# A change to a kernel

A Trainium2 kernel in Tile for eight cores. Each change is traced through the code before it is run; then its result is given, and at the end why.

## The inputs

From the reference program:

~~~python
D_MODEL = 1024
BATCH = 1
SEQ = 1024
DEPTH = 1
GRID_W = 64
D_MIX = D_MODEL
GDN_WIDTH = D_MIX // 2
NA_WIDTH = D_MIX - GDN_WIDTH
GDN_HEAD_DIM = 128
GDN_HEADS = GDN_WIDTH // GDN_HEAD_DIM
NA_HEAD_DIM = 64
NA_HEADS = NA_WIDTH // NA_HEAD_DIM
CONV_WIDTH = 5
GDN_CHUNK = 64
GDN_CONV_CH = 3 * GDN_WIDTH
NA_WIN_R = 8
NA_WIN_C = 16
NA_QBLK_C = 16
NA_KSPAN_C = NA_QBLK_C + NA_WIN_C
D_FF = 4 * D_MODEL
DEEPNORM_ALPHA = (2 * DEPTH) ** 0.25
DEEPNORM_BETA = (8 * DEPTH) ** -0.25
LN_EPS = 1e-5
RMS_EPS = 1e-6
SPLIT_POINTS = (3 * GDN_WIDTH, 4 * GDN_WIDTH, 4 * GDN_WIDTH + 2 * GDN_HEADS, 4 * GDN_WIDTH + 4 * GDN_HEADS)
D_IN = 4 * GDN_WIDTH + 4 * GDN_HEADS + 3 * NA_WIDTH
kernel_name = "hybrid_gdn_natten_deepnorm_encoder"
_first_inputs = setup_float32
_narrow_inputs = setup_float32
~~~

The reference program's inputs, by name, type and shape, before any split over the cores:

~~~text
x: bfloat16 [1, 1024, 1024]
ln_in_g: bfloat16 [1024]
ln_in_b: bfloat16 [1024]
w_in: bfloat16 [1, 1024, 3600]
conv_w: bfloat16 [1, 5, 1536]
a_log: bfloat16 [1, 2, 4]
dt_bias: bfloat16 [1, 2, 4]
gdn_norm_g: bfloat16 [1, 128]
rpb: bfloat16 [1, 8, 15, 31]
na_norm_g: bfloat16 [1, 64]
w_out: bfloat16 [1, 1024, 1024]
ln1_g: bfloat16 [1, 1024]
ln1_b: bfloat16 [1, 1024]
w1: bfloat16 [1, 1024, 4096]
b1: bfloat16 [1, 4096]
w2: bfloat16 [1, 4096, 1024]
b2: bfloat16 [1, 1024]
ln2_g: bfloat16 [1, 1024]
ln2_b: bfloat16 [1, 1024]
~~~

## The kernel

This version passes the check below. Parts that the changes do not touch are left out, as marked.

~~~python
import math
from contextlib import ExitStack
import ml_dtypes
import numpy as np
import concourse.bass as bass
from concourse import mybir
from concourse import replica_groups as rgp
F32 = mybir.dt.float32
BF = mybir.dt.bfloat16
ACT = mybir.ActivationFunctionType
ALU = mybir.AluOpType
AX = mybir.AxisListType
# ... lines 13 to 15 left out
NT = 8
# ... lines 17 to 25 left out
def _na_valid(own_reversed):
# ... lines 27 to 30 left out
    c0 = np.clip(c - 8, 0, 48)
# ... lines 32 to 46 left out
def _consts():
    i = np.arange(128)
    eye = np.eye(128)
    perm = np.stack([eye, eye[::-1]])
    lv = np.zeros((128, 7, 128))
    for n in range(7):
        b = 1 << n
        s, c = i[:, None], i[None, :]
        lv[:, n, :] = -1.0 * ((s // (2 * b) == c // (2 * b)) & ((s // b) % 2 == 0) & ((c // b) % 2 == 1))
# ... lines 56 to 63 left out
    cb = np.concatenate([eye, np.ones((128, 128)), tri, sl, neg, eye[::-1], nw, np.full((128, 128), 1.0 / 128),
                         lv.reshape(128, 896)], axis=1)
    cf = np.concatenate([tri, sl, np.ones((128, 128)), eye[::-1]], axis=1)
# ... lines 67 to 72 left out
def kernel(tc, ins, outs):
    with ExitStack() as st:
        _body(tc, ins, outs, st)
def _body(tc, ins, outs, st):
# ... lines 77 to 85 left out
    NCB = cb.shape[1]
    ET = mybir.EngineType
    pre0 = act.preload_act_table_set("natural_log_exp_and_others")
# ... lines 89 to 91 left out
    def pl(name, side, bufs=1, stack=None, **kw):
        return (stack or st).enter_context(tc.tile_pool(name=name, bufs=bufs, side=side, **kw))
    ps = st.enter_context(tc.tile_pool(name="ps", bufs=1, space=PSUM))
    P1 = pl("persist", "left")
    WB = pl("wbuf", "left", bufs=3)
    projst, mixst, lnst = ExitStack(), ExitStack(), ExitStack()
    EA = pl("early", "left", stack=projst)
    MB = pl("mixb", "right", stack=mixst)
    LN = pl("lnin", "right", stack=lnst)
    TAGS = {"A": 2, "G": 4, "N": 1, "O": 1}
    def bank(name, dt=F32, tag="A"):
        return ps.tile([128, 512 if dt == F32 else 1024], dt, name=name, tag=tag, bufs=TAGS[tag])
    def v3(ap, c=128):
        return ap.rearrange("p (a c) -> p a c", c=c)
# ... lines 106 to 109 left out
    x = ins["x"][0]
    w_in = ins["w_in"][0]
    cbt = P1.tile([128, NCB], BF, name="cbt")
    eye, ones_b, tri_b, sl_b, neg, flip = [cbt[:, 128 * i:128 * i + 128] for i in range(6)]
    nwt = cbt[:, 768:1024]
    mean_b = cbt[:, 1024:1152]
    lvm = cbt[:, 1152:2048]
    cft = P1.tile([128, 512], F32, name="cft")
    tri, sl, ones_f, flip_f = [cft[:, 128 * i:128 * i + 128] for i in range(4)]
    pm = P1.tile([128, 128], BF, name="pm")
    rowsA = P1.tile([16, 128], BF, name="rowsA")
    rowsC = P1.tile([15, 128], BF, name="rowsC")
    rows = P1.tile([NROW, 128], BF, name="rows")
    perm_rows = P1.tile([15, 15], BF, name="perm_rows")
    al2 = P1.tile([128, 16], BF, name="al2")
    WQ, WK, WV, WNQ, WNK, WNV, WAB = [128 * i for i in range(7)]
    wraw = EA.tile([128, 8, 784], BF, name="wraw")
    spq = [None]
    in_manual = [False]
    def after(ins, other):
        tc.add_manual_dep(ins.ins, other.ins.name, mybir.DependencyInfo(mybir.DependencyClass.Sync, mybir.DependencyReason.DATA), reason="order of loads")
    def spd(out, in_):
        if spq[0] is None or in_manual[0]:
            spq[0] = sp.dma_start(out=out, in_=in_)
        else:
            with tc.issue_after(spq[0].ins):
                spq[0] = sp.dma_start(out=out, in_=in_)
# ... lines 137 to 143 stand in the diff
    bmask = EA.tile([128, 3, 384], BF, name="bmask")
    strip = nc.dram_tensor("rp_strip", [2 * RL1], BF)
    dj = nc.dram_tensor("rp_cols", [2, 3, 16, 19, 32], BF)
    Zt = [[MB.tile([128, 4, 128], BF, name=f"Z{n}_{h}") for h in range(2)] for n in range(1, 7)]
    wlt = [[MB.tile([128, 4, 128], BF, name=f"wl{n}_{h}") for h in range(2)] for n in range(1, 7)]
    eye4 = eye.unsqueeze(1).to_broadcast([128, 4, 128])
    def const(name, v):
        t = P1.tile([128, 1], F32, name=name)
# ... lines 152 to 155 left out
    def early_loads():
        act.dma_start(out=cbt[:, 0:1152], in_=h_cb[:, 0:1152])
        act.dma_start(out=rowsA[0:8, :], in_=ins["ln_in_g"].rearrange("(k p) -> k p", p=128))
        act.dma_start(out=rowsA[8:16, :], in_=ins["ln_in_b"].rearrange("(k p) -> k p", p=128))
        act.dma_start(out=al2[:, 0:8], in_=ins["a_log"].rearrange("a b c -> (a b c)").partition_broadcast(128))
        act.dma_start(out=al2[:, 8:16], in_=ins["dt_bias"].rearrange("a b c -> (a b c)").partition_broadcast(128))
# ... lines 162 to 173 left out
        spd(cbt[:, 1152:NCB], h_cb[:, 1152:NCB])
# ... lines 175 to 178 left out
        spd(wz[:], w_in[:, 1536:2048].rearrange("(k p) f -> p k f", p=128))
    def vec_dmas():
        for s in (1, 2, 0):
            pool.dma_start(out=rowsC[5 * s:5 * s + 5, :], in_=ins["conv_w"][0, :, bass.ds(hd * 128 + s * 512, 128)])
        pool.dma_start(out=perm_rows[:], in_=h_rp[bass.ds(dr, 1)].rearrange("a p f -> (a p) f"))
        src = ins["rpb"].rearrange("l h r c -> l h (r c)")[0, bass.ds(hd * 2, 2), :]
        pool.dma_start(out=v3(rps[:], RL1)[:, 0:2, PAD:PAD + 465], in_=src.unsqueeze(0))
        pool.dma_start(out=rows[0:1, :], in_=ins["gdn_norm_g"][:, :])
    def vec_dmas2():
        pool.dma_start(out=rows[1:33, :], in_=ins["b1"][0].rearrange("(k p) -> k p", p=128))
        pool.dma_start(out=rows[33:34, 0:64], in_=ins["na_norm_g"][:, :])
        pool.dma_start(out=rows[33:34, 64:128], in_=ins["na_norm_g"][:, :])
        pool.dma_start(out=rows[34:42, :], in_=ins["ln1_g"][0].rearrange("(k p) -> k p", p=128))
        pool.dma_start(out=rows[42:50, :], in_=ins["ln1_b"][0].rearrange("(k p) -> k p", p=128))
    def flip_rpb():
        r4 = v3(rps[:], RL1)
# ... lines 195 to 202 left out
    def bias_dmas():
        dj0 = dj[:]
        for h in range(2):
            for ti in range(3):
                bias_last.append(spd(bias[:, h * 3 + ti, :], bass.AP(dj0.tensor, (h * 3 + ti) * 16 * 608, [[32, 8], [608, 16], [1, 384]])))
# ... lines 208 to 217 left out
    cols = P1.tile([128, 65], F32, name="cols")
    colsb = P1.tile([128, 15], BF, name="colsb")
    cols1a = P1.tile([128, 16], F32, name="cols1a")
    dg = EA.tile([128, 15, 128], BF, name="dg")
    def taps():
        pcols = bank("pcols", tag="N")
        pe.matmul(pcols[:, 0:15], lhsT=rowsC[:], rhs=perm_rows[:], start=True, stop=True)
        dve.tensor_copy(out=colsb[:], in_=pcols[:, 0:15])
        for s in (1, 2, 0):
            pool.tensor_tensor(out=dg[:, 5 * s:5 * s + 5, :], in0=eye.unsqueeze(1).to_broadcast([128, 5, 128]),
                               in1=colsb[:, 5 * s:5 * s + 5].unsqueeze(2).to_broadcast([128, 5, 128]), op=ALU.mult)
    def other_cols():
        pcols = bank("pcols2", tag="N")
        pe.matmul(pcols[:, 0:NROW], lhsT=rows[:], rhs=eye[0:NROW, 0:NROW], start=True, stop=True)
        dve.tensor_copy(out=cols[:, 15:65], in_=pcols[:, 0:NROW])
        dve.tensor_scalar(out=cols1a[:], in0=cols[:, 49:65], scalar1=ALPHA, scalar2=None, op0=ALU.mult)
    colsA = P1.tile([128, 16], F32, name="colsA")
    xT = EA.tile([128, 8, 768], BF, name="xT")
    mvs, rss, pts = {}, {}, {}
    def ln_stats(i):
# ... lines 238 to 249 left out
        act.activation(out=rs[:], in_=mv[:, 1:2], func=ACT.Ln, bias=epsln[:])
        act.activation(out=rs[:], in_=rs[:], func=ACT.Exp, scale=-0.5)
        mvs[i], rss[i] = mv, rs
    def ln_stats_act(i):
        mv = LN.tile([128, 2], F32, name=f"mv{i}")
        rs = LN.tile([128, 1], F32, name=f"rs{i}")
        jk = LN.tile([128, D], BF, name="jk", tag="jk", bufs=1)
        act.activation(out=jk[:], in_=xt[i][:], func=ACT.Copy, scale=-1.0 / D, accum_out=mv[:, 0:1])
        act.activation(out=jk[:], in_=xt[i][:], func=ACT.Square, bias=mv[:, 0:1], accum_out=mv[:, 1:2])
        act.activation(out=rs[:], in_=mv[:, 1:2], func=ACT.Ln, scale=1.0 / D, bias=epsln[:])
        act.activation(out=rs[:], in_=rs[:], func=ACT.Exp, scale=-0.5)
# ... lines 261 to 269 stand in the diff
        w = 512 if gp == 0 else 256
        per = 2 if gp == 0 else 4
        for k in range(8):
            o = (k % per) * w + a * 128
            pe.transpose(pts[gp][k // per][:, o:o + 128], xn[:, k * 128:(k + 1) * 128], pm[:])
    def ln_evac(gp, k, on_act):
# ... lines 276 to 279 left out
        if on_act:
            act.activation(out=o, in_=src, func=ACT.Identity, scale=colsA[:, k:k + 1], bias=colsA[:, 8 + k:9 + k])
        else:
            dve.tensor_scalar(out=o, in0=src, scalar1=colsA[:, k:k + 1], scalar2=colsA[:, 8 + k:9 + k], op0=ALU.mult, op1=ALU.add)
    def proj(off, lo, n, tag="A"):
        p = bank("pj", tag=tag)
# ... lines 286 to 288 left out
    hx = [EA.tile([128, 516], BF, name=f"hx{s}") for s in range(3)]
# ... lines 290 to 292 left out
    abx = P1.tile([128, 4, 16], F32, name="abx")
    ext = P1.tile([128, 4, 16], F32, name="ext")
    gbt = P1.tile([128, 4, 16], F32, name="gbt")
    nea = P1.tile([128, 8], F32, name="nea")
    gbo = P1.tile([128, 2, 4], F32, name="gbo")
    absel = P1.tile([128, 4, 2], F32, name="absel")
    absnd = P1.tile([128, 4, 2], F32, name="absnd")
    abrcv = P1.tile([128, 4, 2], F32, name="abrcv")
    SEC = (WQ, WK, WV)
    def ab_prep():
        act.activation(out=nea[:], in_=al2[:, 0:8], func=ACT.Exp)
    def ab_proj():
        p = bank("pab", tag="O")
# ... lines 306 to 308 left out
        pab = v3(p[:, 0:64], 16)
        dve.tensor_tensor(out=abx[:, :, 0:8], in0=pab[:, :, 0:8], in1=al2[:, 8:16].unsqueeze(1).to_broadcast([128, 4, 8]), op=ALU.add)
        dve.tensor_scalar(out=ext[:, :, 8:16], in0=pab[:, :, 8:16], scalar1=-1.0, scalar2=80.0, op0=ALU.mult, op1=ALU.min)
        dve.scalar_tensor_tensor(out=ext[:, :, 0:8], in0=abx[:, :, 0:8], scalar=-1.0, in1=abx[:, :, 0:8], op0=ALU.mult, op1=ALU.min)
    def ab_act():
        act.activation(out=ext[:], in_=ext[:], func=ACT.Exp)
        act.activation(out=abx[:, :, 8:16], in_=ext[:, :, 0:8], func=ACT.Ln, bias=1.0)
    def ab_fin():
# ... lines 317 to 319 left out
        dve.scalar_tensor_tensor(out=gbt[:, :, 0:8], in0=gbt[:, :, 0:8], scalar=-1.0, in1=nea[:].unsqueeze(1).to_broadcast([128, 4, 8]), op0=ALU.mult, op1=ALU.mult)
# ... lines 321 to 323 left out
        for e in range(2):
            dve.tensor_copy(out=gbo[:, e, :], in_=gbt[:, :, bass.ds(pid + 8 * e, 1)].rearrange("p a b -> p (a b)"))
    def ab_flip():
        p = bank("pabf", tag="O")
        pe.matmul(p[:, 0:8], lhsT=flip_f, rhs=absel[:].rearrange("p a b -> p (a b)"), start=True, stop=True)
        dve.tensor_copy(out=absnd[:], in_=v3(p[:, 0:8], 2)[:, ::-1, :])
    def section_proj(s):
        p = proj(SEC[s], 0, 512, tag="G")
        if s == 1:
            dve.tensor_copy(out=hx[s][:, 2:514], in_=p[:])
        else:
            act.copy(out=hx[s][:, 2:514], in_=p[:])
    xh2 = EA.tile([128, 8, 2], BF, name="xh2")
    def halo_x():
        for m in range(2):
            o = xh2[:, 4 * m:4 * m + 4, :]
            g_, b_ = [colsA[:, c + 4 * m:c + 4 * m + 4].unsqueeze(2).to_broadcast([128, 4, 2]) for c in (0, 8)]
            t = EA.tile([128, 4, 2], F32, name=f"xh2f{m}")
            dve.tensor_tensor(out=t[:], in0=v3(pts[1][m][:], 256)[:, :, 0:2], in1=g_, op=ALU.mult)
            dve.tensor_tensor(out=o, in0=t[:], in1=b_, op=ALU.add)
    def halos():
        p = bank("phalo", tag="N")
# ... lines 346 to 351 left out
    def section_conv(s):
        p = bank("pconv", tag="G")
        for tap in range(5):
            pe.matmul(p[:], lhsT=dg[:, 5 * s + tap, :], rhs=hx[s][:, tap:tap + 512], start=(tap == 0), stop=(tap == 4))
        act.activation(out=own[s][:], in_=p[:], func=ACT.Silu)
        silu[s] = dve.tensor_copy(out=snd[s][:], in_=own[s][:, ::-1])
    GBL = {}
    def sm(name, n=4, dt=F32):
        return P1.tile([128, n], dt, name=name)
    bet, exs, ngc, Es, egs = {}, {}, {}, {}, {}
    gtm = [[MB.tile([128, 4, 128], BF, name=f"gt{h}{m}", tag=f"gt{m}", bufs=1) for m in range(2)] for h in range(2)]
    def gates0(h, g, beta):
        ghb, glo = sm(f"ghb{h}", 4, BF), sm(f"glo{h}")
        first = dve.tensor_copy(out=ghb[:], in_=g)
        dve.tensor_tensor(out=glo[:], in0=g, in1=ghb[:], op=ALU.subtract)
# ... lines 367 to 376 stand in the diff
        pgc = bank("pgc", tag="O")
        pe.matmul(pgc[:, 0:4], lhsT=tri, rhs=g, start=True, stop=True)
        pe.matmul(pgc[:, 4:8], lhsT=sl, rhs=g, start=True, stop=True)
        pe.matmul(pgc[:, 8:12], lhsT=ones_f, rhs=g, start=True, stop=True)
        ex, negc = sm(f"ex{h}", 12), sm(f"negc{h}")
        E_, eg = MB.tile([128, 4, 128], BF, name=f"E{h}"), MB.tile([128, 4, 128], BF, name=f"eg{h}")
        gh, gl = v2(gtm[h][0][:]), v2(gtm[h][1][:])
        p = bank("pdt", tag="G")
        pe.matmul(p[:], lhsT=sl_b, rhs=gh, start=True, stop=False)
        pe.matmul(p[:], lhsT=sl_b, rhs=gl, start=False, stop=False)
        pe.matmul(v3(p[:]), lhsT=eye, rhs=neg.unsqueeze(1).to_broadcast([128, 4, 128]), start=False, stop=True)
        act.activation(out=ex[:], in_=pgc[:, 0:12], func=ACT.Exp)
        act.activation(out=v2(E_[:]), in_=p[:], func=ACT.Exp)
        p = bank("pgb", tag="G")
        pe.matmul(p[:], lhsT=ones_b, rhs=gh, start=True, stop=False)
        pe.matmul(p[:], lhsT=ones_b, rhs=gl, start=False, stop=True)
        last = act.activation(out=v2(eg[:]), in_=p[:], func=ACT.Exp)
        dve.tensor_scalar(out=negc[:], in0=ex[:, 0:4], scalar1=-1.0, scalar2=None, op0=ALU.mult)
        exs[h], ngc[h], Es[h], egs[h] = ex, negc, E_, eg
        return last
    OWN = P1.tile([128, 8, 128], BF, name="OWN")
    xaT = P1.tile([128, 8, 128], BF, name="xaT")
    zs = P1.tile([128, 512], BF, name="zs")
# ... lines 400 to 411 stand in the diff
        return own[s][:] if h == 0 else rcv[s][:]
    ss = P1.tile([128, 16], F32, name="ss")
    bp, kds, rinv = sm("bp", 8), sm("kds", 8), sm("rinv", 8)
    rk = sm("rk", 8)
    sqs = {}
    def sumsq_a(s, h):
        sq = sqs[s, h] = MB.tile([128, 512], BF, name="sq", tag="sq", bufs=2)
        dve.tensor_tensor(out=sq[:], in0=hs_(s, h), in1=hs_(s, h), op=ALU.mult)
    def sumsq_b(s, h, col):
        sq = sqs[s, h]
        p = bank("pss", tag="N")
        for i in range(4):
            pe.matmul(p[:, i:i + 1], lhsT=sq[:, i * 128:(i + 1) * 128], rhs=ones_b[:, 0:1], start=True, stop=True)
        dve.tensor_scalar(out=ss[:, col:col + 4], in0=p[:, 0:4], scalar1=RMS_EPS if s == 1 else 0.0, scalar2=None, op0=ALU.add)
    def sumsq(s, h, col):
        sumsq_a(s, h)
        sumsq_b(s, h, col)
# ... lines 429 to 435 stand in the diff
        p = pkk[h] = bank("pkk", tag="G")
        for i in range(4):
            pe.matmul(p[:, i * 128:(i + 1) * 128], lhsT=ch(1, 4 * h + i), rhs=ch(1, 4 * h + i), start=True, stop=True)
    vT = MB.tile([128, 12, 64], BF, name="vT")
    def na_v():
        p = proj(WNV, 0, 512, tag="G")
        act.copy(out=v2(vT[:, 0:8, :]), in_=p[:])
# ... lines 443 to 448 left out
    if True:
# ... lines 450 to 456 left out
        pcolA = bank("pcolA", tag="A")
        pe.matmul(pcolA[:, 0:16], lhsT=rowsA[:], rhs=eye[0:16, 0:16], start=True, stop=True)
        dummy = bank("dummy", tag="O")
        def warm(n):
            for _ in range(n):
                pe.matmul(dummy[:], lhsT=eye, rhs=cbt[:, 0:512], start=True, stop=True)
        warm(8)
# ... lines 464 to 466 left out
        ln_apply(0)
        warm(2)
        ln_stats_act(2)
        ln_stats(3)
        ln_apply(1)
        warm(3)
        ln_stats(4)
        ln_apply(2)
        ln_apply(3)
        flip_rpb()
        taps()
        warm(1)
# ... lines 479 to 489 left out
        act.preload_act_table_set("silu_and_others")
        ln_apply(4)
        halo_x()
        ab_fin()
        section_proj(0)
        ab_flip()
# ... lines 496 to 512 stand in the diff
        return rgp.CoreAddress.from_physical(dst), rgp.get_dma_mask_from_physical(src, dst)
    with tc.collective(replica_groups=GROUPS, shared_outs=[abrcv[:]] + [r_[:] for r_ in rcv], sems=4, stream="pair", alternate_barrier_sems=True) as cc:
        cnt = None
        for arm in tc.SwitchCoreId([ET.Pool], n=128):
# ... lines 517 to 520 left out
            cc.remote_dma(abrcv[:], absnd[:], remote_sem=cc.sems[3], **kw)
            for s in (1, 2, 0):
                cc.remote_dma(rcv[s][:], snd[s][:], remote_sem=cc.sems[s], **kw)
        cc.wait_inc(cc.sems[3], cnt, acquire=[abrcv[:]])
        for s in (1, 2, 0):
            cc.wait_inc(cc.sems[s], cnt, acquire=[rcv[s][:]])
    rcvd = P1.tile([128, 1], BF, name="rcvd")
    wout = P1.tile([128, 8, 1024], BF, name="wout")
    w1v = ins["w1"][0].rearrange("(k p) f -> p k f", p=128)
    w2v = ins["w2"][0].rearrange("(k p) f -> p k f", p=128)
    w1c, w2c = [], []
    def load_w(P, which, c):
        if which == 1:
            t = P.tile([128, 8, 512], BF, name=f"w1c{c}", tag="wc")
            spd(t[:], w1v[:, :, c * 512:(c + 1) * 512])
            w1c.append(t)
        else:
# ... lines 538 to 543 stand in the diff
        return GB.tile([128, 4, 128], BF, name=name, **kw)
    def lev(n):
        return lvm[:, n * 128:(n + 1) * 128].unsqueeze(1).to_broadcast([128, 4, 128])
    def pp(ap, n):
        return ap.rearrange("p (i m b) -> p i m b", i=4, b=1 << n)
# ... lines 549 to 551 left out
    kd = [t1k(f"kd{h}") for h in range(2)]
    pq = [t1k(f"pq{h}") for h in range(2)]
    qd = [t1k(f"qd{h}") for h in range(2)]
    igl = [t1k(f"igl{h}") for h in range(2)]
    MT = [t1k(f"MT{h}") for h in range(2)]
    QP = [t1k(f"QP{h}") for h in range(2)]
    r = [GB.tile([128, 4, 256], BF, name=f"r{h}") for h in range(2)]
    uw = [GB.tile([128, 4, 256], BF, name=f"uw{h}") for h in range(2)]
    def start_wt(h):
        p = pkk[h]
        for i in range(4):
            dve.scalar_tensor_tensor(out=wt[h][:, i, :], in0=p[:, i * 128:(i + 1) * 128], scalar=bp[:, 4 * h + i:4 * h + i + 1],
                                     in1=Es[h][:, i, :], op0=ALU.mult, op1=ALU.mult)
        dve.tensor_tensor(out=XT[h][:], in0=wt[h][:], in1=lev(0), op=ALU.mult)
        dve.tensor_tensor(out=XT[h][:], in0=XT[h][:], in1=eye4, op=ALU.add)
        for n in range(1, 7):
            e = dve if n in (1, 2) else pool
            e.tensor_tensor(out=part(wlt[n - 1][h][:], n, 1), in0=part(wt[h][:], n, 1), in1=part(lev(n), n, 1), op=ALU.mult)
    def start_x(h):
        p = bank("pxt", BF, tag="G")
        for i in range(4):
            pe.transpose(p[:, i * 128:(i + 1) * 128], XT[h][:, i, :], eye)
        act.copy(out=X[h][:], in_=v3(p[:, 0:512]))
    def lz(n, h):
        Z = Zt[n - 1][h]
        p = bank("pZ", tag="G")
        pe.matmul(pp(p[:, 0:256], n), lhsT=eye, rhs=part(eye4, n, 0), start=True, stop=False)
        for i in range(4):
            pe.matmul(p[:, i * 64:(i + 1) * 64].rearrange("p (m b) -> p m b", b=1 << n), lhsT=wlt[n - 1][h][:, i, :], rhs=part(X[h][:], n, 0)[:, i], start=False, stop=(i == 3))
        act.copy(out=part(Z[:], n, 0), in_=pp(p[:, 0:256], n))
    def lx(n, h):
        Z = Zt[n - 1][h]
        if n < 6:
            px = bank("pX", tag="G")
# ... lines 586 to 588 left out
        p = bank("pXT", tag="G")
        for i in range(4):
            pe.matmul(p[:, i * 64:(i + 1) * 64].rearrange("p (m b) -> p m b", b=1 << n), lhsT=Z[:, i, :], rhs=part(XT[h][:], n, 1)[:, i], start=True, stop=True)
        act.copy(out=part(XT[h][:], n, 1), in_=pp(p[:, 0:256], n))
    def keys(h):
        c4 = slice(4 * h, 4 * h + 4)
        dve.tensor_tensor(out=kds[:, c4], in0=bp[:, c4], in1=exs[h][:, 4:8], op=ALU.mult)
        act.activation(out=rk[:, c4], in_=ss[:, c4], func=ACT.Ln)
        act.activation(out=rinv[:, c4], in_=rk[:, c4], func=ACT.Exp, scale=0.5)
        p = bank("pkt", BF)
        p2 = bank("pvt", BF)
        for i in range(4):
            pe.transpose(p[:, i * 128:(i + 1) * 128], ch(1, 4 * h + i), eye)
        for i in range(4):
            pe.transpose(p2[:, i * 128:(i + 1) * 128], ch(2, 4 * h + i), eye)
        dve.tensor_tensor(out=r[h][:, :, 128:256], in0=v3(p[:, 0:512]), in1=bc(ngc[h][:]), op=ALU.mult)
        for i in range(4):
            act.activation(out=r[h][:, i, 0:128], in_=p2[:, i * 128:(i + 1) * 128], func=ACT.Copy, scale=rinv[:, 4 * h + i:4 * h + i + 1])
        dve.tensor_tensor(out=kd[h][:], in0=v3(p[:, 0:512]), in1=bc(kds[:, c4]), op=ALU.mult)
    def queries(h):
        p = bank("pkq", tag="G")
        for i in range(4):
            pe.matmul(p[:, i * 128:(i + 1) * 128], lhsT=ch(1, 4 * h + i), rhs=ch(0, 4 * h + i), start=True, stop=True)
        for i in range(4):
            dve.scalar_tensor_tensor(out=pq[h][:, i, :], in0=p[:, i * 128:(i + 1) * 128], scalar=bp[:, 4 * h + i:4 * h + i + 1],
                                     in1=Es[h][:, i, :], op0=ALU.mult, op1=ALU.mult)
        pool.tensor_tensor(out=v2(qd[h][:]), in0=hs_(0, h), in1=v2(egs[h][:]), op=ALU.mult)
        pool.tensor_tensor(out=igl[h][:], in0=eye4, in1=bc(exs[h][:, 8:12]), op=ALU.mult)
    def fin_uw(h):
        for i2 in range(2):
            p = bank("puw", tag="G")
            for a in range(2):
# ... lines 621 to 630 stand in the diff
            pe.matmul(p[:, i * 128:(i + 1) * 128], lhsT=uw[h][:, i, 128:256], rhs=kd[h][:, i, :], start=True, stop=True)
        dve.tensor_tensor(out=MT[h][:], in0=v3(p[:]), in1=igl[h][:], op=ALU.add)
        p = bank("pQ", tag="G")
        for i in range(4):
            pe.matmul(p[:, i * 128:(i + 1) * 128], lhsT=uw[h][:, i, 128:256], rhs=pq[h][:, i, :], start=True, stop=True)
        dve.tensor_tensor(out=QP[h][:], in0=v3(p[:]), in1=qd[h][:], op=ALU.add)
    SGW = 132
    sg = GB.tile([128, 8, SGW], BF, name="sg")
    nas = GB.tile([128, 8, 128], BF, name="nas")
# ... lines 640 to 665 stand in the diff
    vx = MB.tile([128, 12, 256], BF, name="vx")
    ona = GB.tile([128, 512], BF, name="ona")
    onav = v3(ona[:], 64)
    def na_bias():
        for h in range(2):
            for ti in range(3):
                pool.tensor_tensor(out=bias[:, 3 * h + ti, :], in0=bias[:, 3 * h + ti, :], in1=bmask[:, ti, :], op=ALU.add)
    def na_k():
        p = proj(WNK, 0, 512, tag="G")
        act.copy(out=v2(nk[:, 0:8, :]), in_=p[:])
    def na_q():
        p = proj(WNQ, 0, 512)
        act.activation(out=nq[:].rearrange("p j (r c) -> p r j c", c=16), in_=p[:].rearrange("p (r j c) -> p r j c", j=4, c=16), func=ACT.Copy, scale=0.125)
    def na_k2():
        p = proj(WNK, 512, 256)
        act.copy(out=v2(nk[:, 8:12, :]), in_=p[:, 0:256])
    def na_v2():
        p = proj(WNV, 512, 256)
        act.copy(out=v2(vT[:, 8:12, :]), in_=p[:, 0:256])
# ... lines 685 to 688 left out
    def na_vx():
        pool.memset(vx[:, :, 64:192], 1.0)
        for b0, nb in ((0, 8), (8, 4)):
            p = bank("pvx", BF)
            for b in range(nb):
                pe.transpose(p[:, b * 128:(b + 1) * 128], vblk[:, (b0 + b) // 4, (b0 + b) % 4, :], eye)
            pv = v3(p[:, 0:nb * 128])
            cp = act.copy
            cp(out=vx[:, b0:b0 + nb, 0:64], in_=pv[:, :, 0:64])
            cp(out=vx[:, b0:b0 + nb, 192:256], in_=pv[:, :, 64:128])
    po_ = {}
    prs, prts = {}, {}
    def na_sc(s):
        h, j = s // 4, s % 4
        hp = slice(64 * h, 64 * h + 64)
        p = bank("psc", tag="A")
        ti = (0, 1, 1, 2)[j]
        pe.matmul(p[:, 0:384], lhsT=flip, rhs=bias[:, h * 3 + ti, :], start=True, stop=False)
        pe.matmul(p[:, 0:384], lhsT=nq[hp, j, :], rhs=nk[hp, :, SPANS[j]:SPANS[j] + 32], start=False, stop=True)
        nm = GB.tile([128, 1], F32, name="nm", tag="nm", bufs=4)
        dve.tensor_reduce(out=nm[:], in_=p[:, 0:384], axis=AX.X, op=ALU.max, negate=True)
        pr = prs[s] = GB.tile([128, 384], BF, name="pr", tag="pr", bufs=2)
        act.activation(out=pr[:], in_=p[:, 0:384], func=ACT.Exp, bias=nm[:])
    def na_tr(s):
        pr = prs[s]
        pt = bank("ppt", BF, tag="N")
        for b in range(3):
            pe.transpose(pt[:, b * 128:(b + 1) * 128], pr[:, b * 128:(b + 1) * 128], eye)
        prt = prts[s] = GB.tile([128, 384], BF, name="prt", tag="prt", bufs=4)
        dve.tensor_copy(out=prt[:], in_=pt[:, 0:384])
    def na_pv(s):
        h, j = s // 4, s % 4
        if j == 0:
            po_[h] = bank("pno", tag="O")
        po, prt = po_[h], prts[s]
        for b in range(3):
            pe.matmul(po[:, j * 128:(j + 1) * 128], lhsT=vx[:, b * 4 + j, 128 * h:128 * h + 128], rhs=prt[:, b * 128:(b + 1) * 128], start=(b == 0), stop=(b == 2))
    def na_step(s):
        if s < 8:
            na_sc(s)
        if 0 <= s - 1 < 8:
# ... lines 730 to 766 stand in the diff
        lx(1, 0)
        na_q()
        lz(1, 1)
        sumsq_a(0, 0)
        na_v2()
        lx(1, 1)
        na_vblk()
        lz(2, 0)
        na_k2()
        sumsq_b(0, 0, 8)
        lz(2, 1)
        lx(2, 0)
        keys(0)
        lx(2, 1)
        sumsq_a(0, 1)
# ... lines 782 to 787 stand in the diff
    WB2 = pl("wbuf2", "left", bufs=5, reuse_waits="tile")
    if True:
        for c in range(3, 8):
            load_w(WB2, 1, c)
        lz(3, 1)
# ... lines 793 to 795 left out
        lz(4, 0)
        queries(0)
        na_step(0)
        lz(4, 1)
# ... lines 800 to 802 left out
        lz(5, 0)
        queries(1)
        na_step(2)
        lz(5, 1)
        lx(5, 0)
        na_step(3)
        lx(5, 1)
        lz(6, 0)
# ... lines 811 to 837 stand in the diff
        with tc.collective(replica_groups=GROUPS, shared_outs=[dst[:]], sems=1) as cc:
            (recv,) = cc.sems
            inc = cc.remote_dma_broadcast_einops(dst[:], src[:], remote_sem=recv, rearrange="R P S F -> S P R F")
            cc.wait_inc(recv, inc, acquire=[dst[:]])
    rna = P1.tile([128, 8, 128], BF, name="rna")
    rg = P1.tile([128, 8, SGW], BF, name="rg")
# ... lines 844 to 851 stand in the diff
    LB = pl("late", "right", reuse_waits="tile")
    WB3 = pl("wbuf3", "right", bufs=5, reuse_waits="tile")
    g2b = LB.tile([128, D], BF, name="g2b")
    b2b = LB.tile([128, D], BF, name="b2b")
# ... lines 856 to 868 stand in the diff
    for i in range(4):
        dve.tensor_scalar(out=dgs[:, i, :], in0=eye, scalar1=ssc[:, i:i + 1], scalar2=None, op0=ALU.mult)
# ... lines 871 to 877 stand in the diff
    orn = LB.tile([128, 512], F32, name="orn")
# ... lines 879 to 885 stand in the diff
    for hf in range(2):
        for kk in range(4):
            pe.matmul(pm1[hf][:, kk * 128:(kk + 1) * 128], lhsT=xaT[:, 4 * hf + kk, :], rhs=eye, start=(kk == 0), stop=False)
    for hf in range(2):
        for m in range(4):
            pe.matmul(pm1[hf][:], lhsT=og[:, m * 128:(m + 1) * 128], rhs=wout[:, m, hf * 512:(hf + 1) * 512], start=False, stop=False)
    for hf in range(2):
        for m in range(4):
            pe.matmul(pm1[hf][:], lhsT=ont[:, m, :], rhs=wout[:, 4 + m, hf * 512:(hf + 1) * 512], start=False, stop=(m == 3))
    def norm_stats(banks, nm):
        bs = LB.tile([128, 2, 6], F32, name=f"bs{nm}")
        mv = LB.tile([128, 2], F32, name=f"mv{nm}")
        rs = LB.tile([128, 1], F32, name=f"rs{nm}")
        for hf in range(2):
            dve.bn_stats(out=bs[:, hf, :], in_=banks[hf][:])
        dve.bn_aggr(out=mv[:], in_=bs[:])
        act.activation(out=rs[:], in_=mv[:, 1:2], func=ACT.Ln, bias=epsln[:])
        act.activation(out=rs[:], in_=rs[:], func=ACT.Exp, scale=-0.5)
        return mv, rs
    mv1, rs1 = norm_stats(pm1, "1")
    xh = LB.tile([128, D], BF, name="xh")
    nmr = LB.tile([128, 1], F32, name="nmr")
    dve.tensor_scalar(out=nmr[:], in0=mv1[:, 0:1], scalar1=rs1[:], scalar2=-1.0, op0=ALU.mult, op1=ALU.mult)
    dve.tensor_scalar(out=xh[:, 0:512], in0=pm1[0][:], scalar1=mv1[:, 0:1], scalar2=rs1[:], op0=ALU.subtract, op1=ALU.mult)
    act.activation(out=xh[:, 512:1024], in_=pm1[1][:], func=ACT.Identity, scale=rs1[:], bias=nmr[:])
    x1T = LB.tile([128, 8, 128], BF, name="x1T")
    x1a = LB.tile([128, 8, 128], BF, name="x1a")
    px = [bank("px1", BF), bank("px2", BF)]
    for k in (0, 4, 1, 5, 2, 6, 3, 7):
        pe.transpose(px[k // 4][:, (k % 4) * 128:(k % 4) * 128 + 128], xh[:, k * 128:(k + 1) * 128], pm[:])
    for k in (0, 4, 1, 5, 2, 6, 3, 7):
        src = px[k // 4][:, (k % 4) * 128:(k % 4) * 128 + 128]
        if k >= 4:
            act.activation(out=x1T[:, k, :], in_=src, func=ACT.Identity, scale=cols[:, 49 + k:50 + k], bias=cols[:, 57 + k:58 + k])
        else:
            dve.tensor_scalar(out=x1T[:, k, :], in0=src, scalar1=cols[:, 49 + k:50 + k], scalar2=cols[:, 57 + k:58 + k], op0=ALU.mult, op1=ALU.add)
    dve.tensor_scalar(out=x1a[:], in0=x1T[:], scalar1=ALPHA, scalar2=None, op0=ALU.mult)
    hT = LB.tile([128, 32, 128], BF, name="hT")
    for c in range(8):
        p = bank("pf1", tag="G")
        rl = LB.tile([128, 512], F32, name="rl", tag="rl", bufs=3)
# ... lines 927 to 929 left out
        for f in range(4):
            fs = slice(f * 128, (f + 1) * 128)
            act.activation(out=rl[:, fs], in_=p[:, fs], func=ACT.Relu, bias=cols[:, 16 + 4 * c + f:17 + 4 * c + f])
        dve.tensor_tensor(out=hT[:, 4 * c:4 * c + 4, :].rearrange("p a c -> p (a c)"), in0=rl[:], in1=rl[:], op=ALU.mult)
    pm2 = [bank("pm2a", tag="O"), bank("pm2b", tag="N")]
    for hf in range(2):
        pe.matmul(pm2[hf][:], lhsT=ones_b[0:1, :], rhs=b2r[0:1, hf * 512:(hf + 1) * 512], start=True, stop=False)
        for kk in range(4):
            pe.matmul(pm2[hf][:, kk * 128:(kk + 1) * 128], lhsT=x1a[:, 4 * hf + kk, :], rhs=eye, start=False, stop=False)
# ... lines 939 to 944 left out
    for hf in range(2):
        hs = slice(hf * 512, (hf + 1) * 512)
        dve.scalar_tensor_tensor(out=yt[:, hs], in0=pm2[hf][:], scalar=mv2[:, 0:1], in1=g2b[:, hs], op0=ALU.subtract, op1=ALU.mult)
        dve.scalar_tensor_tensor(out=fin[:, hs], in0=yt[:, hs], scalar=rs2[:], in1=b2b[:, hs], op0=ALU.mult, op1=ALU.add)
    al = LB.tile([128, 8, D], BF, name="al")
    with tc.collective(replica_groups=GROUPS, shared_outs=[al[:]], sems=2, stream="gather", alternate_barrier_sems=True) as cc:
        cnts = {}
        for arm in tc.SwitchCoreId([ET.Pool], n=128):
# ... lines 953 to 955 left out
            for hf in range(2):
                hs = slice(hf * 512, (hf + 1) * 512)
                cc.remote_dma(al[:, me, hs], fin[:, hs], remote_sem=cc.sems[hf], pid=to.pnc, routing_id=to.rid, dma_engine_mask=mask)
        with tc.If(pid == 0):
            for hf in range(2):
                hs = slice(hf * 512, (hf + 1) * 512)
# ... lines 962 to 964 left out
~~~

## The check

Each version is built for the chip and then run in the instruction-level simulator with its race detector on. The run must end, and the outputs must be finite and agree with the reference within bounds. A version can fail by a data race, a semaphore race, a deadlock, NaN or inf, wrong values, a read of memory that it has not written, or a refusal by the build. The simulator fills memory that was never written with NaN and refuses most reads of bytes that still belong to an earlier tile. Tile gives a tile its slot at its first write; tiles of one tag take their slots in the order in which the code first writes them, while other ready work may be reordered; a deadlock over slots is found when the kernel is built.

## Change 1, to the kernel above

~~~diff
--- before.py
+++ after.py
@@ -137,7 +137,7 @@
         return spq[0]
     def wcol(dst, off, width=128):
         spd(wraw[:, :, dst:dst + width], w_in[:, bass.ds(off, width)].rearrange("(k p) f -> p k f", p=128))
-    wz = P1.tile([128, 8, 512], BF, name="wz")
+    wz = EA.tile([128, 8, 512], BF, name="wz")
     xt = [LN.tile([128, D], BF, name=f"xt{i}") for i in range(6)]
     rps = LN.tile([1, 4 * RL1], BF, name="rps")
     bias = MB.tile([128, 6, 384], BF, name="bias")
@@ -261,9 +261,16 @@
         mvs[i], rss[i] = mv, rs
         negated.add(i)
     negated = set()
-    def ln_apply(i):
+    def ln_apply_a(i):
         xn = LN.tile([128, D], BF, name="xn", tag="xn", bufs=4)
         dve.tensor_scalar(out=xn[:], in0=xt[i][:], scalar1=mvs[i][:, 0:1], scalar2=rss[i][:], op0=ALU.add if i in negated else ALU.subtract, op1=ALU.mult)
+        xns[i] = xn
+    xns = {}
+    def ln_apply(i):
+        ln_apply_a(i)
+        ln_apply_t(i)
+    def ln_apply_t(i):
+        xn = xns[i]
         gp, a = i // 4, i % 4
         if a == 0:
             pts[gp] = [bank(f"pt{gp}{m}", BF, tag=tg) for m, tg in enumerate("GGGG" if gp == 0 else "AA")]
@@ -367,10 +374,7 @@
         for i in range(4):
             dve.tensor_scalar(out=gtm[h][0][:, i, :], in0=tri_b, scalar1=g[:, i:i + 1], scalar2=None, op0=ALU.mult)
         for i in range(4):
-            if i < 2:
-                act.activation(out=gtm[h][1][:, i, :], in_=tri_b, func=ACT.Copy, scale=glo[:, i:i + 1])
-            else:
-                dve.tensor_scalar(out=gtm[h][1][:, i, :], in0=tri_b, scalar1=glo[:, i:i + 1], scalar2=None, op0=ALU.mult)
+            dve.tensor_scalar(out=gtm[h][1][:, i, :], in0=tri_b, scalar1=glo[:, i:i + 1], scalar2=None, op0=ALU.mult)
         bet[h] = beta
         return first
     def gates1(h, g):
@@ -400,12 +404,22 @@
     def own_tokens():
         own_tile = nc.s_assert_within(hd + dr * (3 - hd * 2), 0, 3)
         pool.tensor_copy(out=OWN[:], in_=xT[:].rearrange("p k (a c) -> p k a c", c=128)[:, :, bass.ds(own_tile, 1), :].rearrange("p k a c -> p k (a c)"))
-    def gate():
-        pz = bank("pz", tag="O")
+    zc = P1.tile([128, 512], F32, name="zc")
+    ze = P1.tile([128, 512], F32, name="ze")
+    def gate_mm():
+        pz = bank("pz", tag="G")
         for e in range(4):
             for k in range(8):
                 pe.matmul(pz[:, e * 128:(e + 1) * 128], lhsT=wz[:, k, e * 128:(e + 1) * 128], rhs=OWN[:, k, :], start=(k == 0), stop=(k == 7))
-        return act.activation(out=zs[:], in_=pz[:], func=ACT.Silu)
+        act.copy(out=zc[:], in_=pz[:])
+        pool.tensor_scalar(out=ze[:], in0=zc[:], scalar1=-80.0, scalar2=None, op0=ALU.max)
+    def gate_act(m):
+        if m == 0:
+            act.activation(out=ze[:], in_=ze[:], func=ACT.Exp, scale=-1.0)
+        elif m == 1:
+            act.activation(out=ze[:], in_=ze[:], func=ACT.Ln, bias=1.0)
+        else:
+            act.activation(out=ze[:], in_=ze[:], func=ACT.Exp, scale=-1.0)
     def ch(s, n):
         return own[s][:, n * 128:(n + 1) * 128] if n < 4 else rcv[s][:, (n - 4) * 128:(n - 3) * 128]
     def hs_(s, h):
@@ -429,7 +443,6 @@
     pkk = {}
     def start_a(h):
         c4 = slice(4 * h, 4 * h + 4)
-        sumsq(1, h, 4 * h)
         dve.reciprocal(out=bp[:, c4], in_=ss[:, c4])
         dve.tensor_tensor(out=bp[:, c4], in0=bp[:, c4], in1=bet[h], op=ALU.mult)
     def start_kk(h):
@@ -496,17 +509,13 @@
         halos()
         ln_stats(5)
         section_conv(1)
+        gates0(0, gbo[:, 0, :], gbo[:, 1, :])
         section_conv(2)
+        sumsq_a(1, 0)
         section_conv(0)
-        ln_apply(5)
-        gates0(0, gbo[:, 0, :], gbo[:, 1, :])
         dj_dmas()
         bias_dmas()
         pre2 = act.preload_act_table_set("natural_log_exp_and_others")
-        gates1(0, gbo[:, 0, :])
-        start_a(0)
-        start_kk(0)
-        na_v()
     def peer_of(arm, rank):
         src = rgp.logical_to_physical_core_id(arm.logical)
         dst = rgp.logical_to_physical_core_id(arm.logical - arm.logical % 8 + rank)
@@ -538,6 +547,20 @@
             t = P.tile([128, 4, 1024], BF, name=f"w2c{c}", tag="wc")
             spd(t[:], w2v[:, 4 * c:4 * c + 4, :])
             w2c.append(t)
+    gb1 = [abrcv[:, :, e:e + 1].rearrange("p a b -> p (a b)") for e in range(2)]
+    gates0(1, gb1[0], gb1[1])
+    sumsq_a(1, 1)
+    gates1(0, gbo[:, 0, :])
+    sumsq_b(1, 0, 0)
+    start_kk(0)
+    start_a(0)
+    gates1(1, gb1[0])
+    sumsq_b(1, 1, 4)
+    start_kk(1)
+    start_a(1)
+    gate_mm()
+    ln_apply_a(5)
+    ln_apply_t(5)
     lnst.close()
     GB = pl("gdn", "right", stack=mixst, reuse_waits="tile")
     def t1k(name, **kw):
@@ -621,10 +644,7 @@
                 i = 2 * i2 + a
                 pe.matmul(p[:, a * 256:(a + 1) * 256], lhsT=XT[h][:, i, :], rhs=r[h][:, i, :], start=True, stop=True)
             o = uw[h][:, 2 * i2:2 * i2 + 2, :]
-            if i2 == 0:
-                dve.tensor_copy(out=o, in_=v3(p[:], 256))
-            else:
-                act.copy(out=o, in_=v3(p[:], 256))
+            act.copy(out=o, in_=v3(p[:], 256))
     def fin_mq(h):
         p = bank("pM", tag="G")
         for i in range(4):
@@ -640,26 +660,27 @@
     def slot(n):
         return bass.ds(dr * (7 - 2 * n) + n, 1)
     scan = {"S": None}
-    def scan_half(h):
-        pS, pO = [bank("pSa", tag="G"), bank("pSb", tag="G")], [bank("poa", tag="G"), bank("pob", tag="G")]
-        for i in range(4):
-            n = 4 * h + i
-            c = slice((i // 2) * 128, (i // 2) * 128 + 128)
-            pSn, pon = pS[i % 2], pO[i % 2]
-            S = scan["S"]
-            if n < NT - 1:
-                pe.matmul(pSn[:, c], lhsT=kd[h][:, i, :], rhs=uw[h][:, i, 0:128], start=True, stop=(n == 0))
-                if n > 0:
-                    pe.matmul(pSn[:, c], lhsT=MT[h][:, i, :], rhs=S[:], start=False, stop=True)
-            pe.matmul(pon[:, c], lhsT=uw[h][:, i, 0:128], rhs=pq[h][:, i, :], start=True, stop=(n == 0))
+    def scan_chunk(n):
+        h, i = n // 4, n % 4
+        if i == 0:
+            scan["b"] = [bank("pSa", tag="G"), bank("pSb", tag="G")], [bank("poa", tag="G"), bank("pob", tag="G")]
+        pS, pO = scan["b"]
+        c = slice((i // 2) * 128, (i // 2) * 128 + 128)
+        pSn, pon = pS[i % 2], pO[i % 2]
+        S = scan["S"]
+        if n < NT - 1:
+            pe.matmul(pSn[:, c], lhsT=kd[h][:, i, :], rhs=uw[h][:, i, 0:128], start=True, stop=(n == 0))
             if n > 0:
-                pe.matmul(pon[:, c], lhsT=S[:], rhs=QP[h][:, i, :], start=False, stop=True)
-            if n < NT - 1:
-                S = GB.tile([128, 128], BF, name="S", tag="S", bufs=3)
-                act.copy(out=S[:], in_=pSn[:, c])
-                scan["S"] = S
-            o = sg[:, slot(n), 0:128].rearrange("p a c -> p (a c)")
-            dve.tensor_copy(out=o if n < 4 else o[:, ::-1], in_=pon[:, c])
+                pe.matmul(pSn[:, c], lhsT=MT[h][:, i, :], rhs=S[:], start=False, stop=True)
+        pe.matmul(pon[:, c], lhsT=uw[h][:, i, 0:128], rhs=pq[h][:, i, :], start=True, stop=(n == 0))
+        if n > 0:
+            pe.matmul(pon[:, c], lhsT=S[:], rhs=QP[h][:, i, :], start=False, stop=True)
+        if n < NT - 1:
+            S = GB.tile([128, 128], BF, name="S", tag="S", bufs=3)
+            act.copy(out=S[:], in_=pSn[:, c])
+            scan["S"] = S
+        o = sg[:, slot(n), 0:128].rearrange("p a c -> p (a c)")
+        dve.tensor_copy(out=o if n < 4 else o[:, ::-1], in_=pon[:, c])
     nq = MB.tile([128, 4, 128], BF, name="nq")
     nk = MB.tile([128, 12, 64], BF, name="nk")
     vblk = MB.tile([128, 3, 4, 128], BF, name="vblk")
@@ -730,37 +751,41 @@
             na_tr(s - 1)
         for d in {2: (0,), 3: (1,), 4: (2,), 5: (3,), 8: (4, 5), 9: (6,), 10: (7,)}.get(s, ()):
             na_pv(d)
-    def na_norm(h):
-        hp = slice(64 * h, 64 * h + 64)
+    lnn = {}
+    def na_norm_a(h, c0, c1):
         po = po_[h]
         sqn = GB.tile([128, 512], BF, name="sqn", tag="sqn", bufs=1)
-        act.activation(out=sqn[:], in_=po[:], func=ACT.Square)
+        act.activation(out=sqn[:, c0:c1], in_=po[:, c0:c1], func=ACT.Square)
+        lnn[h, c0] = sqn
+    def na_norm_b(h, c0, c1):
+        hp = slice(64 * h, 64 * h + 64)
+        sqn = lnn[h, c0]
         pn = bank("pns", tag="N")
-        pe.matmul(pn[:], lhsT=nwt[:, 128 * h:128 * h + 128], rhs=sqn[:], start=True, stop=True)
-        ln_ = GB.tile([128, 512], F32, name="ln_", tag="ln_", bufs=1)
-        act.activation(out=ln_[hp, :], in_=pn[hp, :], func=ACT.Ln)
-        act.activation(out=ln_[hp, :], in_=ln_[hp, :], func=ACT.Exp, scale=-0.5)
-        for j in range(4):
-            js = slice(j * 128, (j + 1) * 128)
-            dve.scalar_tensor_tensor(out=onav[hp, :, 16 * j:16 * j + 16], in0=v3(po[hp, js], 16),
-                                     scalar=cols[hp, 48:49], in1=v3(ln_[hp, js], 16), op0=ALU.mult, op1=ALU.mult)
-    gb1 = [abrcv[:, :, e:e + 1].rearrange("p a b -> p (a b)") for e in range(2)]
+        pe.matmul(pn[:, c0:c1], lhsT=nwt[:, 128 * h:128 * h + 128], rhs=sqn[:, c0:c1], start=True, stop=True)
+        if c0 == 0:
+            lnn[h] = GB.tile([128, 512], F32, name="ln_", tag="ln_", bufs=1)
+        ln_ = lnn[h]
+        act.activation(out=ln_[hp, c0:c1], in_=pn[hp, c0:c1], func=ACT.Ln)
+        act.activation(out=ln_[hp, c0:c1], in_=ln_[hp, c0:c1], func=ACT.Exp, scale=-0.5)
+    def na_norm_c(h):
+        hp = slice(64 * h, 64 * h + 64)
+        pv, lv = [t[hp, :].rearrange("p (j r c) -> p r j c", j=4, c=16) for t in (po_[h], lnn[h])]
+        for r_ in range(8):
+            o = nas[hp, slot(r_ // 2), 64 * (r_ % 2):64 * (r_ % 2) + 64].rearrange("p a (j c) -> p (a j) c", j=4)
+            dve.scalar_tensor_tensor(out=o, in0=pv[:, r_], scalar=cols[hp, 48:49], in1=lv[:, r_], op0=ALU.mult, op1=ALU.mult)
     if True:
-        gates0(1, gb1[0], gb1[1])
-        gates1(1, gb1[0])
         start_wt(0)
-        start_a(1)
         start_x(0)
-        start_kk(1)
+        start_wt(1)
+        na_v()
         arrived = dve.tensor_copy(out=rcvd[:], in_=rcv[0][:, 0:1])
         spd(wout[:], ins["w_out"][0].rearrange("(k p) f -> p k f", p=128))
         after(spq[0], arrived)
         for c in range(3):
             load_w(WB, 1, c)
-        na_k()
-        start_wt(1)
         lz(1, 0)
         start_x(1)
+        na_k()
         for k in range(4):
             ln_evac(1, k, False)
             ln_evac(1, 4 + k, True)
@@ -782,6 +807,10 @@
         lz(3, 0)
         na_vx()
         sumsq_b(0, 1, 12)
+        pool.memset(sg[:, :, 128:SGW], 0.0)
+        pool.memset(nas[:], 0.0)
+        for n in range(NT):
+            pool.tensor_copy(out=sg[:, slot(n), 128:129].rearrange("p a c -> p (a c)"), in_=ss[:, 8 + n:9 + n])
         other_cols()
         na_bias()
     projst.close()
@@ -811,27 +840,34 @@
         na_step(4)
         lz(6, 1)
         lx(6, 0)
+        fin_uw(0)
         na_step(5)
         lx(6, 1)
-        fin_uw(0)
-        na_norm(0)
+        fin_mq(0)
+        fin_uw(1)
         na_step(6)
-        fin_uw(1)
-        fin_mq(0)
+        na_norm_a(0, 0, 512)
+        gate_act(0)
+        scan_chunk(0)
+        fin_mq(1)
+        scan_chunk(1)
         na_step(7)
-        fin_mq(1)
-        pool.memset(sg[:, :, 128:SGW], 0.0)
-        pool.memset(nas[:], 0.0)
-        for n in range(NT):
-            pool.tensor_copy(out=sg[:, slot(n), 128:129].rearrange("p a c -> p (a c)"), in_=ss[:, 8 + n:9 + n])
-        scan_half(0)
+        scan_chunk(2)
+        na_norm_b(0, 0, 512)
+        scan_chunk(3)
+        na_norm_c(0)
+        scan_chunk(4)
         na_step(8)
+        scan_chunk(5)
         na_step(9)
+        scan_chunk(6)
         na_step(10)
-        scan_half(1)
-        na_norm(1)
-        for n in range(4):
-            pool.tensor_copy(out=nas[:, slot(n), :].rearrange("p a c -> p (a c)"), in_=ona[:, n * 128:(n + 1) * 128])
+        scan_chunk(7)
+        na_norm_a(1, 0, 512)
+        na_norm_b(1, 0, 512)
+        na_norm_c(1)
+        gate_act(1)
+        gate_act(2)
     reg.close()
     in_manual[0] = False
     def a2a(dst, src):
@@ -844,8 +880,7 @@
     a2a(rg, sg)
     a2a(rna, nas)
     dve.tensor_scalar(out=xaT[:], in0=OWN[:], scalar1=ALPHA, scalar2=None, op0=ALU.mult)
-    with tc.issue_after(gate().ins):
-        act.preload_act_table_set("natural_log_exp_and_others")
+    dve.scalar_tensor_tensor(out=zs[:], in0=zc[:], scalar=cols[:, 15:16], in1=ze[:], op0=ALU.mult, op1=ALU.mult)
     ont = P1.tile([128, 4, 128], BF, name="ont")
     got = dve.tensor_copy(out=ont[:], in_=rna[:, bass.ds(dr * 4, 4), :])
     mixst.close()
@@ -856,13 +891,18 @@
     b2r = LB.tile([1, D], BF, name="b2r")
     for c in range(5):
         load_w(WB3, 2, c)
-        if c == 1:
+        if c == 0:
             after(spq[0], got)
     spd(g2b[:], ins["ln2_g"][0].partition_broadcast(128))
     spd(b2b[:], ins["ln2_b"][0].partition_broadcast(128))
     spd(b2r[:], ins["b2"][:, :])
     for c in range(5, 8):
         load_w(WB, 2, c)
+    def warm_after(n, ins):
+        with tc.issue_after(ins.ins):
+            d = bank("warm", tag="A")
+            for _ in range(n):
+                pe.matmul(d[:], lhsT=eye, rhs=cbt[:, 0:512], start=True, stop=True)
     dgs = LB.tile([128, 4, 128], BF, name="dgs")
     ssc = LB.tile([128, 4], F32, name="ssc")
     dve.tensor_scalar(out=ssc[:], in0=rg[:, 0:4, 128:129].rearrange("p a c -> p (a c)"), scalar1=128.0 * RMS_EPS, scalar2=None, op0=ALU.mult)
@@ -871,7 +911,7 @@
     osum = LB.tile([128, 4, 128], F32, name="osum")
     dve.tensor_tensor(out=osum[:], in0=rg[:, 0:4, 0:128], in1=rg[:, 4:8, 0:128], op=ALU.add)
     osq = LB.tile([128, 512], BF, name="osq")
-    act.activation(out=osq[:], in_=osum[:].rearrange("p a c -> p (a c)"), func=ACT.Square)
+    osq_i = act.activation(out=osq[:], in_=osum[:].rearrange("p a c -> p (a c)"), func=ACT.Square)
     p = bank("pos")
     pe.matmul(p[:], lhsT=ones_b, rhs=dgs[:].rearrange("p a c -> p (a c)"), start=True, stop=False)
     pe.matmul(p[:], lhsT=mean_b, rhs=osq[:], start=False, stop=True)
@@ -879,7 +919,7 @@
     act.activation(out=orn[:], in_=p[:], func=ACT.Ln, bias=epso[:])
     act.activation(out=orn[:], in_=orn[:], func=ACT.Exp, scale=-0.5)
     ozg = LB.tile([128, 512], F32, name="ozg")
-    dve.scalar_tensor_tensor(out=ozg[:], in0=osum[:].rearrange("p a c -> p (a c)"), scalar=cols[:, 15:16], in1=zs[:], op0=ALU.mult, op1=ALU.mult)
+    dve.tensor_tensor(out=ozg[:], in0=osum[:].rearrange("p a c -> p (a c)"), in1=zs[:], op=ALU.mult)
     og = LB.tile([128, 512], BF, name="og")
     dve.tensor_tensor(out=og[:], in0=ozg[:], in1=orn[:], op=ALU.mult)
     pm1 = [bank("pm1a", tag="O"), bank("pm1b", tag="N")]
~~~

### Trace

1. Hunks in order.
- `wz` moves from `P1` to `EA`.
- `ln_apply` splits into `_a` and `_t`, joined by `xns`.
- `gates0` builds the `glo` half on the Vector engine only.
- `gate` becomes `gate_mm` (tag G, new `zc` and `ze`) plus `gate_act`.
- `start_a` loses `sumsq`.
- The first part is reordered. `gates1`, `start_kk`, `start_a`, `gate_mm` and `ln_apply(5)` now follow the collective.
- `fin_uw` copies on ScalarE only.
- `scan_half` becomes `scan_chunk`, and `na_norm` becomes a/b/c, writing `nas` directly.
- `na_v`, `na_k` and the fills of `sg` and `nas` move.
- The tail order changes. `zs` is now a product, the `after` moves to `c == 0`, and `warm_after` and `osq_i` are defined without use.

2. `wz` lifetime. Writer: `spd(wz[:], ...)` in `early_loads`. Only reader: `gate_mm`, called before `lnst.close()` and so before `projst.close()`. `WB2` reuses that space with `reuse_waits="tile"`, so its loads wait on the matmuls.

3. Space, in bytes per partition, while `EA` and `GB` are both open.
- `P1`: about 40,064, with `zc` and `ze` adding 4,096.
- `WB`: 24,576.
- `EA`: 12,544 + 2,304 + 3,840 + 12,288 + 3,168 + 96 + 8,192 = 42,432.
- `MB`: 24,576 + 4,608 + 2,048 + 4,096 + 2,048 + 1,536 + 1,024 + 1,536 + 3,072 + 6,144 + 9,216 = 59,904, with `own`, `snd`, `rcv` taken as nine 1,024-byte tiles.
- `GB`: about 40,384, counting `ona`, which is now never written.
The sum is about 207,360 against roughly 212,992 usable (the Trainium skill's SBUF page gives about 208 KiB on trn2). The tiles at the left-out lines 549 to 551 and 290 to 292 are estimates, so the total is not exact. It fits with about 5.5 KiB. In the late phase `P1` is 4 KiB smaller than before.

4. `gtm`: does the new order cycle? Both heads share tags `gt0` and `gt1` with `bufs=1`. `gates0(1, ...)` now stands before `gates1(0, ...)`, so the write of `gtm[1][0]` waits for the last reader of `gtm[0][0]`. That reader is the pair of matmuls in `gates1(0)` over `gh` into `pdt` and `pgb`. Do those need `gates0(1)`? `pdt` needs a G bank; the earlier ones (`pconv`, three times) are emptied by Silu. The matmul operands are `sl_b`, `gh`, `gl` and `eye`, all written by `gates0(0)` or constants. `pgc` needs the O bank, emptied by the `absnd` copy of `ab_flip`. `pgb` needs only another G slot. No edge leads back to `gates0(1)`, so the stalled Vector writes wait on PE work whose inputs come from earlier Vector writes. That is a delay and not a cycle.

5. `sq` has `bufs=2`. `sumsq_a(1,0)` and `sumsq_a(1,1)` take both, and `sumsq_b` for each comes before `sumsq_a(0,0)` needs a third. `ss` columns 0:4 and 4:8 are written before each `start_a` reads them with `reciprocal`. `bet[1]` is set by `gates0(1)`. `rcv[1]` and `abrcv` are read after the `cc.wait_inc` calls that acquire them.

6. G banks after the collective: `pdt`, `pgb`, `pkk0`, `pdt`, `pgb`, `pkk1`, `pz`, `pxt`. Only `pkk0` and `pkk1` stay open, until `start_wt(0)` and `start_wt(1)`. The first stays for `start_wt(0)`, which needs `bp` and `Es[0]`, both ready. The other two slots turn over through ScalarE copies. `na_v` finds a slot.

7. A banks: `pts[1]` takes both at `ln_apply(4)` and holds them to `ln_evac(1, ...)`. Does anything now ask for A in between? `gate_mm`, `na_v` and `na_k` all use G. `na_q`, the first A user, follows the evacuation. `ln_apply_t(5)` has `gp=1, a=1`, so it writes beside tile 4. `halo_x` read only columns of tile 4, already transposed. `xns[5]` is set by `ln_apply_a(5)`, and `xt[5]` still belongs to `LN`.

8. `gate_mm` inputs: `OWN` is written by `own_tokens`, whose call is not printed. It reads `xT`, an `EA` tile, and no printed line before `projst.close()` calls it. Lines 479 to 489 are left out and precede `gate_mm`. The four column groups in `pz` run one after another, so each `start` finds the previous group finished. The GpSimd `max` reads `zc` in SBUF, not PSUM.

9. Gate values: `ze = max(z, -80)`, then exp(-ze), at most about 5.5e34 and finite, then ln(1+e), then exp of its negative: the sigmoid. `zs = zc * cols[:,15] * ze` is Silu times the gain. The gain formerly multiplied in `ozg`, which now omits it, so it is counted once. The Silu load is gone; Exp and Ln share the natural-log-and-exp set, as the Trainium skill's ScalarE page lists.

10. Scan banks: does `scan_chunk(0)` seize four G slots before `fin_mq(1)`? `bank` is called for all four, yet chunk 0 writes only `pSa` and `poa` (`i % 2 == 0`). `pM` and `pQ` then take the two left and are emptied by the `MT` and `QP` adds. Chunk 1 first writes `pSb` and `pob` into those. At chunk 4, new `pSa` and `poa` need the slots last read at chunk 2, already copied. Chunk 5 likewise follows chunk 3. Chunk 7 skips the state and writes only `pob`. `MT[0]` and `QP[0]` exist before chunk 1, and `MT[1]` and `QP[1]` before chunk 4.

11. `S` rotates over three slots and each is read one chunk later. In one bank, `start` at column 128 (chunk 2) clears the bits of finished column 0 only, whose sum is closed.

12. Attention norm: `po_[0]` is complete at `na_step(5)`, and `na_norm_a(0)` follows step 6. `po_[1]` first takes the single O bank at `na_step(8)`, after `na_norm_c(0)`. The N bank alternates `ppt` and `pns`, each emptied. `sqn` and `ln_`, one slot each, are released by b and c of head 0 before head 1.

13. `na_norm_c` indices: `pv[:, r_]` is `j*128 + r_*16 + c`, and the old code put this at `ona[r*64 + 16j + c]`, copied to slot `r // 2` at offset `64*(r % 2)`. The new destination is the same: r_=0 gives slot 0 offset 0, r_=3 slot 1 offset 64, r_=7 slot 3 offset 64. Shapes are [64,4,16] on all three operands. The only merged extra dimension has size 1. For head 1 every operand starts at partition 64. The earlier `pool.memset(nas[:], 0.0)` covers the same tile and is ordered by the access history.

14. `sg` fill reads `ss[:, 8+n]`, written by `sumsq_b(0,0,8)` and `sumsq_b(0,1,12)`, both before it. `cols` is written by `other_cols` before any norm. The `c == 0` dependency waits on `got`, which rests on the collective and not on a later SP load.

15. Forecast: no fault was found. The riskiest new access is the write of `gtm[1]` ahead of `gates1(0)` on a one-slot tag. It is closed by the `pdt` and `pgb` matmuls needing only `gates0(0)`. The SBUF sum, partly estimated, is the second doubt. The version is expected to pass.

Verdict before the run: it passes the check (chance of passing: 77 in 100).

### Result

The version passed the check.

## Why change 1 passed

A near version deadlocked:

~~~text
concourse.bass_interp.DeadlockException: Deadlock detected!
Tile ppt_1911 (needed by I-1912, InstMatmult from kernel.py::731) is waiting for a slot of tag 'N' of pool 'ps' (bufs=1); all of that tag's slots are held by pns_1873.
If the tiles on a line above must be live at the same time, raise bufs= for their tag or give some of them another tag.
Core 0, ins I-1913, InstMatmult from kernel.py::731 deadlocked waiting for instruction I-1912, InstMatmult from kernel.py::731 to start in instruction I-1913
Core 0, ins I-1914, InstMatmult from kernel.py::731 deadlocked waiting for instruction I-1912, InstMatmult from kernel.py::731 to start in instruction I-1914
[cut]
~~~

From that version to this one (the hunks that bear on the fault; 7 others are left out):

~~~diff
--- before.py
+++ after.py
@@ -751,10 +757,10 @@
         sqn = GB.tile([128, 512], BF, name="sqn", tag="sqn", bufs=1)
         act.activation(out=sqn[:, c0:c1], in_=po[:, c0:c1], func=ACT.Square)
+        lnn[h, c0] = sqn
+    def na_norm_b(h, c0, c1):
+        hp = slice(64 * h, 64 * h + 64)
+        sqn = lnn[h, c0]
         pn = bank("pns", tag="N")
         pe.matmul(pn[:, c0:c1], lhsT=nwt[:, 128 * h:128 * h + 128], rhs=sqn[:, c0:c1], start=True, stop=True)
-        lnn[h, c0] = pn
-    def na_norm_b(h, c0, c1):
-        hp = slice(64 * h, 64 * h + 64)
-        pn = lnn[h, c0]
         if c0 == 0:
             lnn[h] = GB.tile([128, 512], F32, name="ln_", tag="ln_", bufs=1)
~~~

The place where it could most easily break is the one-slot tag `N`, which `pns` and `ppt` share. A `pns` tile gives its slot back only after its last reader, the Ln in `na_norm_b`, and that Ln runs in ScalarE's queue order.

Here `pn = bank("pns", tag="N")`, its matmul and its one reader, the Ln, all stand inside `na_norm_b`; the Exp after it reads `ln_`. That function is called as one piece, after `na_step(7)` has issued its `ppt` transposes for step 6 and before `na_step(8)` asks for the next. So no `ppt` falls between the write of `pns` and its reader.

In the near version `na_norm_a` made `pns` and its matmul, and `na_norm_b` only read it. If its call order was the present one, which no printed hunk changes, `na_tr(6)` of `na_step(7)` fell between the halves. The message agrees: `ppt_1911` waits for tag 'N' while `pns_1873` holds it. Likely closure: the stalled transposes hold TensorE's queue, hence the matmuls of `scan_chunk(2)` behind them, while ScalarE has that chunk's copy to `S`, which needs those matmuls, ahead of the Ln. The printed message does not show that part. The rule is Tile's slot rule, from the message and the code.

On a chip. No chip run of this version is shown, and a pass in the simulator leaves that open.

The trace in hindsight. The forecast was right. The deciding matter, tag `N`, got one sentence in step 12: "the N bank alternates `ppt` and `pns`, each emptied". It is true here, but gives no call order. Step 15 ranked `gtm[1]` riskiest instead.

Step 8 is incomplete and not false: "no printed line before `projst.close()` calls it" and "Lines 479 to 489 are left out and precede `gate_mm`" leave the call open. That is a gap, yet the words are true.

Step 11's "each is read one chunk later" holds for `S`, but its "clears the bits of finished column 0 only" is too narrow: that `start` clears the bits of the whole bank, which does no harm because no other sum is open there. Step 6 is false: "the other two slots turn over through ScalarE copies"; `pdt` and `pgb` are emptied by Exp activations. Step 4's list of matmul operands leaves out `neg` and `ones_b`; both are constants, so its conclusion stands.

Step 3's total used estimates for left-out tiles; the pass settles that it fits. Step 8 rested on left-out lines.

To carry over. When a function that fills a one-slot PSUM tag is split from the function that reads it, list every tile of that tag first written between the two calls, and check that the reader can run without them.
